# A change to a kernel

A Trainium2 kernel in Tile for eight cores. Each change is traced through the code before it is run; then its result is given, and at the end why.

## The inputs

From the reference program:

~~~python
D_MODEL = 1024
BATCH = 1
SEQ = 256
DEPTH = 1
DEC_BATCH = 1
DEC_SEQ = 1024
PAST_LEN = 256
GRID_W = 64
NA_HEADS = 8
NA_HEAD_DIM = D_MODEL // 16
NA_WIDTH = NA_HEADS * NA_HEAD_DIM
NA_KH = 8
NA_KW = 16
POOL_WINDOWS = (2, 4, 8, 16)
POOL_GROUPS = 4
POOL_WIDTH = D_MODEL // 4
POOL_GROUP_DIM = POOL_WIDTH // POOL_GROUPS
CONV_WIDTH = D_MODEL // 4
CONV_K = 31
N_BRANCH = 3
N_IN = 3 * NA_WIDTH + POOL_WIDTH + 2 * CONV_WIDTH + N_BRANCH * D_MODEL
FFN_HIDDEN = ((8 * D_MODEL + 3 * 256 - 1) // (3 * 256)) * 256
N_MOD = 6
EPS = 1e-6
NEG_INF = -1e30
kernel_name = "hybrid_na_pool_conv_prefix_dit_step"
_drawn_inputs = setup_float32
def setup_float32(seed: int = 0) -> dict:
    key = jax.random.key(0)
    ks = jax.random.split(key, 32)
    def nrm(k, shape, scale):
        return scale * jax.random.normal(k, shape, jnp.float32)
    D = D_MODEL
    kv_shape = (DEC_BATCH, DEPTH, PAST_LEN, NA_HEADS, NA_HEAD_DIM)
    return {
        "x_prompt": nrm(ks[0], (BATCH, SEQ, D), 1.0),
        "x_sample": nrm(ks[1], (DEC_BATCH, DEC_SEQ, D), 1.0),
        "cache_k": nrm(ks[2], kv_shape, 1.0),
        "cache_v": nrm(ks[3], kv_shape, 1.0),
        "c": nrm(ks[4], (DEC_BATCH, D), 1.0),
        "c_ctx": nrm(ks[5], (D,), 1.0),
        "w_mod": nrm(ks[6], (DEPTH, D, N_MOD * D), 0.5 * D ** -0.5),
        "b_mod": nrm(ks[7], (DEPTH, N_MOD * D), 0.02),
        "norm1_g": 1.0 + nrm(ks[8], (DEPTH, D), 0.05),
        "norm2_g": 1.0 + nrm(ks[9], (DEPTH, D), 0.05),
        "w_in": nrm(ks[10], (DEPTH, D, N_IN), D ** -0.5),
        "b_gate": nrm(ks[11], (DEPTH, N_BRANCH * D), 0.02),
        "rpb": nrm(ks[12], (DEPTH, NA_HEADS, 2 * NA_KH - 1, 2 * NA_KW - 1), 0.1),
        "w_oa": nrm(ks[13], (DEPTH, NA_WIDTH, D), NA_WIDTH ** -0.5),
        "w_pool": nrm(ks[14], (DEPTH, POOL_GROUPS, POOL_GROUP_DIM, POOL_GROUP_DIM), POOL_GROUP_DIM ** -0.5),
        "pool_scale": 1.0 + nrm(ks[15], (DEPTH, POOL_WIDTH), 0.05),
        "w_ob": nrm(ks[16], (DEPTH, POOL_WIDTH, D), POOL_WIDTH ** -0.5),
        "w_dw": nrm(ks[17], (DEPTH, CONV_K, CONV_WIDTH), CONV_K ** -0.5),
        "b_dw": nrm(ks[18], (DEPTH, CONV_WIDTH), 0.02),
        "conv_norm_g": 1.0 + nrm(ks[19], (DEPTH, CONV_WIDTH), 0.05),
        "conv_norm_b": nrm(ks[20], (DEPTH, CONV_WIDTH), 0.02),
        "w_oc": nrm(ks[21], (DEPTH, CONV_WIDTH, D), CONV_WIDTH ** -0.5),
        "w_out": nrm(ks[22], (DEPTH, D, D), D ** -0.5),
        "w_gu": nrm(ks[23], (DEPTH, D, 2 * FFN_HIDDEN), D ** -0.5),
        "w_down": nrm(ks[24], (DEPTH, FFN_HIDDEN, D), FFN_HIDDEN ** -0.5),
        "final_g": 1.0 + nrm(ks[25], (D,), 0.05),
    }
def setup_float32(seed=0):
    import zlib
    import numpy as np
    out = dict(_drawn_inputs(seed))
    spreads = {}
    factors = {'cache_k': 6.071,
     'cache_v': 5.044,
     'norm2_g': 3.706,
     'b_gate': 8.0,
     'rpb': 64.0,
     'pool_scale': 7.856,
     'b_dw': 8.0,
     'conv_norm_g': 8.0,
     'conv_norm_b': 33.991}
    for name, (base, spread) in spreads.items():
        noise = np.random.default_rng([zlib.crc32(name.encode()), seed]).standard_normal(out[name].shape)
        drawn = base * np.exp(spread * noise) if base else spread * noise
        out[name] = __import__('jax').numpy.asarray(drawn.astype(out[name].dtype))
    for name, factor in factors.items():
        out[name] = (out[name] * factor).astype(out[name].dtype)
    return out
def setup_inputs():
    return {k: jnp.asarray(v).astype(jnp.bfloat16) for k, v in setup_float32(0).items()}
~~~

## The kernel

This version passes the check below. Parts that the changes do not touch are left out, as marked.

~~~python
import numpy as np
from concourse import bass, mybir
from concourse.masks import make_identity
from concourse.replica_groups import (
    PhysicalAddress,
    get_dma_mask_from_physical,
    logical_to_physical_core_id,
)
from concourse.kernels.custom_comms.mesh import tile_mesh_allgather_device
BF = mybir.dt.bfloat16
F32 = mybir.dt.float32
ALU = mybir.AluOpType
AF = mybir.ActivationFunctionType
AX = mybir.AxisListType
GROUPS = [list(range(8))]
NEG = -1e30
NW = 21
def input_shard_spec():
    eight = ("core_a", "core_b", "hbm")
    return {
        "cache_k": (None, None, None, eight, None),
        "cache_v": (None, None, None, eight, None),
        "rpb": (None, eight, None, None),
    }
# ... lines 25 to 31 left out
    hm = np.ones((8, 128, 2), np.float32)
# ... lines 33 to 43 left out
def kernel(tc, ins, outs):
    nc = tc.nc
    V, S, G, T = nc.vector, nc.scalar, nc.gpsimd, nc.tensor
# ... lines 47 to 51 left out
    rpad_d = nc.dram_tensor("rpad_d", [15, 128], BF)
# ... lines 53 to 56 left out
    PE = mybir.EngineType.PE
    sync_dep = mybir.DependencyInfo(mybir.DependencyClass.Sync, mybir.DependencyReason.DATA)
    with tc.tile_pool(name="c", bufs=1) as cp, \
         tc.tile_pool(name="w", bufs=NW) as wpool, \
         tc.tile_pool(name="t", bufs=2) as tp, \
         tc.tile_pool(name="ps", bufs=1, space=bass.MemoryType.PSUM) as pp, \
         tc.manual_schedule(engines={PE, mybir.EngineType.Activation, mybir.EngineType.DVE, mybir.EngineType.SP}):
        def mm():
            return pp.tile([128, 512], F32, name="mm", tag="mm", bufs=3)
        def mmb():
            return pp.tile([128, 1024], BF, name="mmb", tag="mm", bufs=3)
        def mm2():
            return pp.tile([128, 1024], F32, name="sp", tag="sp", bufs=2)
        issued = []
        def wload(src, shape, after=None):
            t = wpool.tile(shape, BF, name="wt", tag="w")
            d = nc.sync.dma_start(out=t[:], in_=src)
            if len(issued) >= 3:
                tc.add_manual_dep(d.ins, issued[-3].ins.name, sync_dep, reason="queue depth")
            if after is not None:
                tc.add_manual_dep(d.ins, after.ins.name, sync_dep, reason="exchange first")
            issued.append(d)
            return t
        def win_tile(c0, after=None):
            return wload(w_in[:, c0:c0 + 256].rearrange("(k p) n -> p k n", p=128), [128, 8, 256], after)
        def all_to_all(out, src, name):
            with tc.collective(replica_groups=GROUPS, shared_outs=[out], sems=1, stream=name) as cc:
                inc = cc.remote_dma_broadcast_einops(out, src, remote_sem=cc.sems[0], rearrange="R P S F -> S P R F")
                cc.wait_inc(cc.sems[0], inc, acquire=[out])
                return cc.last_trigger
        cT = cp.tile([128, 2, 8], BF, name="cT")
        S.dma_start(out=cT[:, 0, :], in_=ins["c"][0].rearrange("(p j) -> p j", j=8))
        S.dma_start(out=cT[:, 1, :], in_=ins["c_ctx"][:].rearrange("(p j) -> p j", j=8))
        early = cp.tile([128, 8192], BF, name="early", tag="gat2")
        xl, junk, xn = (early[:, 1024 * i:1024 * i + 1024] for i in range(3))
        xnh, xh = (early[0:64, 1024 * i:1024 * i + 1024] for i in (3, 4))
        xnc = early[0:32, 5120:6144]
        hT = early[:, 6144:7936].rearrange("p (k n) -> p k n", k=8)
        wm1 = wload(wmod[:, bass.ds(pid * 256, 256)].rearrange("(p j) n -> p j n", j=8), [128, 8, 256])
        nc.sync.dma_start(out=xl, in_=xs_d[bass.ds(pid * 128, 128), :])
        xc32 = cp.tile([32, 1024], BF, name="xc32")
        nc.sync.dma_start(out=xc32[:], in_=xp_d[bass.ds(pid * 32, 32), :])
        wq = [win_tile(0)]
        for i, (src, off) in enumerate(((xp_d, (pid * 32 + 240) % 256), (xs_d, (pid * 128 + 1008) % 1024),
                                        (xp_d, (pid * 32 + 32) % 256), (xs_d, (pid * 128 + 128) % 1024))):
            nc.sync.dma_start(out=xh[16 * i:16 * i + 16, :], in_=src[bass.ds(off, 16), :])
        idb = cp.tile([128, 128], BF, name="idb")
        make_identity(nc, idb[:])
        mhalf = cp.tile([128, 1], F32, name="mhalf")
        V.memset(mhalf[:], -0.5)
        epsc = cp.tile([128, 1], F32, name="epsc")
        V.memset(epsc[:], 1e-6)
        warm = cp.tile([1, 1], F32, name="warm")
        S.activation(warm[:], epsc[0:1, :], AF.Tanh)
        o256 = cp.tile([128, 128], BF, name="o256")
        V.memset(o256[:], 1.0 / 256)
        o1024 = cp.tile([128, 128], BF, name="o1024")
        V.memset(o1024[:], 1.0 / 1024)
        onef = cp.tile([128, 128], F32, name="onef")
        V.memset(onef[:], 1.0)
        wbd = cp.tile([128, 2, 128], BF, name="wbd")
        V.memset(wbd[:], 0.0)
        rp = cp.tile([15, 128], BF, name="rp")
        V.memset(rp[:], 0.0)
        bb = cp.tile([128, 16, 64], BF, name="bb", tag="bb")
        V.memset(bb[:], 0.0)
        cth = cp.tile([128, 2, 8], F32, name="cth")
        S.activation(cth[:], cT[:], AF.Tanh, scale=0.5)
        vra = cp.tile([56, 128], BF, name="vra")
        S.dma_start(out=vra[0:8, :], in_=ins["norm1_g"][0].rearrange("(a p) -> a p", p=128))
        S.dma_start(out=vra[8:56, :], in_=ins["b_mod"][0].rearrange("(a p) -> a p", p=128))
        sT = cp.tile([128, 2, 8], BF, name="sT")
        V.scalar_tensor_tensor(sT[:], cth[:], 1.0, cT[:], op0=ALU.add, op1=ALU.mult)
        def heat(n):
            w_ = pp.tile([128, 8, 128], BF, name="heat", tag="pt")
            for i in range(n):
                T.transpose(w_[:, i % 8, :], idb[:], idb[:])
        recv = cp.tile([128, 8, 480], BF, name="recv", tag="recv")
        V.memset(recv[64:128, :, :], 0.0)
        heat(32)
        def norm1a(src, n, nm):
            ss = cp.tile([n, 1], F32, name="ss" + nm)
            S.activation(junk[0:n, :], src, AF.Square, accum_out=ss[:])
            return ss
        def norm1(src, dst, n, nm, ss=None):
            ss = norm1a(src, n, nm) if ss is None else ss
            V.tensor_scalar(ss[:], ss[:], 1.0 / 1024, 1e-6, op0=ALU.mult, op1=ALU.add)
            r = cp.tile([n, 1], F32, name="rs" + nm)
            pw_ = G.tensor_tensor(r[:], ss[:], mhalf[0:n, :], op=ALU.pow)
            V.tensor_scalar_mul(dst, src, r[:, 0:1])
            return pw_
        def modcols(wts, nb, name):
            ps = mm()
            for b in range(nb):
                for j in range(8):
                    T.matmul(ps[:, 2 * b:2 * b + 2], wts[b // 2][:, j, 128 * (b % 2):128 * (b % 2) + 128], sT[:, :, j],
                             start=(j == 0), stop=(j == 7))
            m = cp.tile([128, 2 * nb], F32, name=name)
            ev = V.tensor_scalar_mul(m[:], ps[:, 0:2 * nb], 0.5)
            al = cp.tile([128, 8, 2 * nb], F32, name=name + "a")
            tile_mesh_allgather_device(tc, al[:], m[:], "R p f -> S p R f", replica_groups=GROUPS, stream=name)
            return al[:].rearrange("p r (b q) -> p (r b) q", q=2), ev
        def two(v):
            return v.unsqueeze(2).to_broadcast((128, v.shape[1], 2))
        a1, ev1 = modcols([wm1], 2, "m1")
        norm1(xl, xn, 128, "l")
        pwc = norm1(xc32[:], xnc, 32, "c")
        ssh = norm1a(xh, 64, "h")
        vr = cp.tile([110, 128], BF, name="vr")
# ... lines 166 to 171 left out
        vdmas.append(G.dma_start(out=vr[40:102, :], in_=ins["w_dw"][0].rearrange("k (c p) -> (k c) p", p=128)))
        vdmas.append(G.dma_start(out=vr[102:110, :], in_=ins["final_g"][:].rearrange("(a p) -> a p", p=128)))
        for d in vdmas:
            tc.add_manual_dep(d.ins, pwc.ins.name, sync_dep, reason="later")
# ... lines 176 to 178 left out
        vta = cp.tile([128, 56], F32, name="vta")
        V.tensor_copy(vta[:], pva[:, 0:56])
        bmt = vta[:, 8:56]
        B1 = cp.tile([128, 8], F32, name="B1")
        V.scalar_tensor_tensor(B1[:], bmt[:, 8:16], 1.0, vta[:, 0:8], op0=ALU.add, op1=ALU.mult)
        wq.append(win_tile(256 * 1, ev1))
        hm = cp.tile([128, 2], F32, name="hm")
# ... lines 186 to 188 left out
        kcr = cp.tile([128, 2, 64], BF, name="kcr")
        nc.sync.dma_start(out=kcr[:], in_=ins["cache_k"][0, 0, :, 0, :].rearrange("(a p) d -> p a d", p=128))
        wq.append(win_tile(256 * 3))
        nc.sync.dma_start(out=rpad_d[:, :], in_=rp[:])
        neg = cp.tile([128, 192], F32, name="neg")
        nc.sync.dma_start(out=neg[:], in_=neg_d[:, :])
        wq.append(win_tile(256 * 4))
        vc = cp.tile([128, 2, 64], BF, name="vc")
        nc.sync.dma_start(out=vc[:], in_=ins["cache_v"][0, 0, :, 0, :].rearrange("(a p) d -> p a d", p=128))
        wq.append(win_tile(256 * 5))
        wc = {1: win_tile(1536 + 256)}
        skew = bass.AP(tensor=rpad_d[:, :].tensor, offset=0, ap=[[1, 64], [128, 15], [1, 64]])
        nc.sync.dma_start(out=bb[0:64, 0:15, :], in_=skew)
        nc.sync.dma_start(out=bb[64:128, 1:16, :], in_=skew)
        wc[2] = win_tile(1536 + 512)
        phs = []
        for k0 in (0, 4):
            ph = mmb()
            phs.append(ph)
            for k in range(k0, k0 + 4):
                T.transpose(ph[:, (k - k0) * 128:(k - k0) * 128 + 128], xn[:, 128 * k:128 * k + 128], idb[:])
        phc = mmb()
        for k in range(8):
            T.transpose(phc[:, 32 * k:32 * k + 32], xnc[:, 128 * k:128 * k + 128], idb[0:32, 0:32])
        heat(22)
        s1 = cp.tile([128, 8, 2], F32, name="s1")
        A1 = cp.tile([128, 8, 2], F32, name="A1")
        V.tensor_tensor(A1[:], a1[:, 8:16, :], two(vta[:, 0:8]), op=ALU.mult)
        V.tensor_tensor(A1[:], A1[:], two(B1[:]), op=ALU.add)
        V.tensor_tensor(s1[:], a1[:, 0:8, :], two(bmt[:, 0:8]), op=ALU.add)
        for k in range(4):
            a, b = (k, k + 4)
            o = 128 * k
            V.tensor_scalar(hT[:, a, 32:160], phs[0][:, o:o + 128], A1[:, a, 0:1], s1[:, a, 0:1], op0=ALU.mult, op1=ALU.add)
            S.activation(hT[:, b, 32:160], phs[1][:, o:o + 128], AF.Identity, scale=A1[:, b, 0:1], bias=s1[:, b, 0:1])
        hc = cp.tile([128, 8, 32], F32, name="hc", tag="th")
        V.tensor_tensor(hc[:], phc[:, 0:256].rearrange("p (k n) -> p k n", k=8), A1[:, :, 1:2].to_broadcast((128, 8, 32)), op=ALU.mult)
        V.tensor_tensor(hT[:, :, 160:192], hc[:], s1[:, :, 1:2].to_broadcast((128, 8, 32)), op=ALU.add)
        send = cp.tile([64, 8, 480], BF, name="send", tag="send")
        def qkv(t):
            ps = mm()
            pv2 = ps[:, 0:320].rearrange("p (b n) -> p b n", b=2)
            for b in range(2):
                for k in (0, 4, 1, 5, 2, 6, 3, 7):
                    T.matmul(pv2[:, b, :], wq[t][:, k, 128 * b:128 * b + 128], hT[:, k, 32:192], start=(k == 0), stop=(k == 7))
            h0 = 4 * (t % 2)
            o = 160 * (t // 2)
            for h in range(2):
                dst = send[:, h0 + h:h0 + h + 3:2, o:o + 160]
                s_ = pv2[64 * h:64 * h + 64, :, :]
                if t % 2:
                    ev = V.tensor_scalar_mul(dst, s_, 0.125) if t < 2 else V.tensor_copy(dst, s_)
                else:
                    ev = S.mul(dst, s_, 0.125) if t < 2 else S.copy(dst, s_)
            return ev
        norm1(xh, xnh, 64, "h", ssh)
        qkv(0)
        qkv(1)
        qkv(2)
        ph = mmb()
        phv = ph[:, 0:512].rearrange("p (k n) -> p k n", k=8)
        for k in range(8):
            T.transpose(phv[:, k, :], xnh[:, 128 * k:128 * k + 128], idb[0:64, 0:64])
        for i, c in enumerate((0, 16, 192, 208)):
            q = 1 - i % 2
            dst = hT[:, :, c:c + 16]
            V.tensor_tensor(dst, phv[:, :, 16 * i:16 * i + 16], A1[:, :, q:q + 1].to_broadcast((128, 8, 16)), op=ALU.mult)
            V.tensor_tensor(dst, dst, s1[:, :, q:q + 1].to_broadcast((128, 8, 16)), op=ALU.add)
        qkv(3)
        pv = mmb()
        T.transpose(pv[:, 0:110], vr[:, :], idb[0:110, 0:110])
        vt = cp.tile([128, 110], F32, name="vt")
        V.tensor_copy(vt[:], pv[:, 0:110])
        V.tensor_scalar_mul(vt[:, 8:32], vt[:, 8:32], 0.5)
        V.tensor_scalar_mul(vt[:, 34:38], vt[:, 34:38], 0.5)
        V.tensor_scalar_mul(vt[:, 40:102], vt[:, 40:102], 0.5)
        arena = cp.tile([128, 8192], BF, name="arena", tag="gat1")
        dg = arena[:, 0:3968].rearrange("p (k n) -> p k n", k=31)
        gt = arena[:, 4096:7936].rearrange("p (k n) -> p k n", k=24)
        for k0 in range(0, 31, 8):
            n = min(8, 31 - k0)
            G.tensor_tensor(dg[:, k0:k0 + n, :], idb[:].unsqueeze(1).to_broadcast((128, n, 128)),
                            vt[:, 41 + 2 * k0:40 + 2 * (k0 + n):2].unsqueeze(2).to_broadcast((128, n, 128)), op=ALU.mult)
        V.tensor_scalar_mul(hT[:, :, 0:32], hT[:, :, 0:32], hm[:, 0:1])
        V.tensor_scalar_mul(hT[:, :, 192:224], hT[:, :, 192:224], hm[:, 1:2])
        kcT = cp.tile([128, 256], BF, name="kcT")
        V.memset(kcT[64:128, :], 0.0)
        pk = mmb()
        for a in range(2):
            T.transpose(pk[0:64, 128 * a:128 * a + 128], kcr[:, a, :], idb[:])
        V.tensor_copy(kcT[0:64, :], pk[0:64, 0:256])
        qkv(4)
        sent = qkv(5)
        all_to_all(recv[0:64, :, :], send[:], "qkv")
        wc[0] = win_tile(1536, sent)
        gorder = [4, 5, 6, 7, 8, 9, 10, 11, 0, 1, 2, 3]
        wg = {t: win_tile(2304 + 256 * t) for t in gorder[:2]}
        for g in range(4):
            h = g % 2
            nc.sync.dma_start(out=wbd[64 * h:64 * h + 64, g // 2, 64 * h:64 * h + 64], in_=ins["w_pool"][0, g])
        rc = cp.tile([128, 2, 160], F32, name="rc")
        nc.sync.dma_start(out=rc[:], in_=rc_d[bass.ds(pid, 1), :, :, :].rearrange("o p c t -> (o p) c t"))
        wg.update({t: win_tile(2304 + 256 * t) for t in gorder[2:8]})
        wob = wload(ins["w_ob"][0].rearrange("(k p) n -> p k n", p=128), [128, 2, 1024])
        woc = wload(ins["w_oc"][0].rearrange("(k p) n -> p k n", p=128), [128, 2, 1024])
        for t in gorder[8:]:
            wg[t] = win_tile(2304 + 256 * t)
        wm2 = wload(wmod[:, bass.ds(pid * 512 + 2048, 256)].rearrange("(p j) n -> p j n", j=8), [128, 8, 256])
        wm3 = wload(wmod[:, bass.ds(pid * 512 + 2304, 256)].rearrange("(p j) n -> p j n", j=8), [128, 8, 256])
        woa = [wload(ins["w_oa"][0][256 * i:256 * i + 256, :].rearrange("(k p) n -> p k n", p=128), [128, 2, 1024]) for i in range(2)]
        wo = [wload(ins["w_out"][0][:, 256 * t:256 * t + 256].rearrange("(k p) n -> p k n", p=128), [128, 8, 256]) for t in range(4)]
        flip = cp.tile([128, 128], BF, name="flip")
        V.tensor_copy(flip[:], neg[:, 64:192])
        V.tensor_tensor(bb[:], bb[:], neg[:, 0:64].unsqueeze(1).to_broadcast((128, 16, 64)), op=ALU.add)
        bbi = cp.tile([128, 10, 64], BF, name="bbi")
        V.tensor_copy(bbi[:, 0:9, :], bb[:, 3:12, :])
# ... lines 305 to 307 left out
        def proj224(w):
            ps = mm()
            o = ps[:, 0:448].rearrange("p (b n) -> p b n", b=2)
            for b in range(2):
                for k in range(8):
                    T.matmul(o[:, b, :], w[:, k, 128 * b:128 * b + 128], hT[:, k, :], start=(k == 0), stop=(k == 7))
            return o
        segs = ((16, 0, 144), (208, 144, 16), (0, 160, 16), (160, 176, 48))
        ca = proj224(wc[1])
        cg = proj224(wc[2])
        th = cp.tile([128, 2, 224], F32, name="th", tag="th")
        S.activation(th[:], cg, AF.Tanh, scale=0.5)
        hw = cp.tile([128, 2, 224], BF, name="hw")
        for (a, o, n) in segs:
            V.scalar_tensor_tensor(hw[:, :, o:o + n], th[:, :, a:a + n], 1.0, ca[:, :, a:a + n], op0=ALU.add, op1=ALU.mult)
        kvo = cp.tile([32, 1024], BF, name="kvo", tag="kvo")
        def new_kv():
            pkv = mmb()
            for kind in range(2):
                for h in range(8):
                    o = 512 * kind + 64 * h
                    c = 160 * (kind + 1) + 128
                    T.transpose(pkv[0:32, o:o + 64], send[:, h, c:c + 32], idb[0:64, 0:64])
            S.copy(kvo[:], pkv[0:32, :])
        xT = cp.tile([128, 8, 160], BF, name="xT", tag="xT")
        def residual():
            for k0 in (0, 4):
                ph = mmb()
                for k in range(k0, k0 + 4):
                    o = (k - k0) * 160
                    cs = slice(128 * k, 128 * k + 128)
                    T.transpose(ph[:, o:o + 128], xl[:, cs], idb[:])
                    T.transpose(ph[:, o + 128:o + 160], xc32[:, cs], idb[0:32, 0:32])
                S.copy(xT[:, k0:k0 + 4, :].rearrange("p k n -> p (k n)"), ph[:, 0:640])
        def gate(t):
            ps = mm()
            for b in range(2):
                for k in range(8):
                    T.matmul(ps[:, 160 * b:160 * b + 160], wg[t][:, k, 128 * b:128 * b + 128], hT[:, k, 32:192], start=(k == 0), stop=(k == 7))
            for b in range(2):
                i = 2 * t + b
                S.activation(gt[:, i, :], ps[:, 160 * b:160 * b + 160], AF.Tanh, scale=0.5, bias=vt[:, 8 + i:9 + i])
        def pool_mix():
            s2 = cp.tile([128, 2, 224], F32, name="s2")
            G.tensor_tensor(s2[:, :, 0:223], pw[:, :, 0:223], pw[:, :, 1:224], op=ALU.add)
            s4 = cp.tile([128, 2, 224], F32, name="s4")
            G.tensor_tensor(s4[:, :, 0:221], s2[:, :, 0:221], s2[:, :, 2:223], op=ALU.add)
            s8 = cp.tile([128, 224], F32, name="s8")
            G.tensor_tensor(s8[:, 0:217], s4[:, 1, 0:217], s4[:, 1, 4:221], op=ALU.add)
            s16 = cp.tile([128, 224], F32, name="s16")
            G.tensor_tensor(s16[:, 0:209], s8[:, 0:209], s8[:, 8:217], op=ALU.add)
            po_ = cp.tile([128, 2, 160], F32, name="po_")
            for (o, n, c) in ((16, 128, 0), (176, 32, 128)):
                for g, w in enumerate((2, 4, 8, 16)):
                    ph = slice(64 * (g % 2), 64 * (g % 2) + 64)
                    i = o - w // 2
                    s_ = (s2[ph, 0, i:i + n], s4[ph, 0, i:i + n], s8[ph, i:i + n], s16[ph, i:i + n])[g]
                    G.tensor_tensor(po_[ph, g // 2, c:c + n], s_, rc[ph, g // 2, c:c + n], op=ALU.mult)
            pl = cp.tile([128, 2, 160], BF, name="pl")
            for (o, n, c) in ((16, 128, 0), (176, 32, 128)):
                G.tensor_tensor(pl[:, :, c:c + n], po_[:, :, c:c + n], pw[:, :, o:o + n], op=ALU.subtract)
            return pl
        acc = cp.tile([128, 2, 192], F32, name="acc")
        acc2 = cp.tile([128, 192], F32, name="acc2")
        def conv0(ks):
            for k in ks:
                a = acc2[:] if k % 2 else acc[:, 0, :]
                w = vt[:, 40 + 2 * k:41 + 2 * k]
                if k == 0:
                    V.tensor_scalar(a, hw[:, 0, 1:193], w, vt[:, 32:33], op0=ALU.mult, op1=ALU.add)
                elif k == 1:
                    V.tensor_scalar(a, hw[:, 0, 2:194], w, None, op0=ALU.mult)
                else:
                    V.scalar_tensor_tensor(a, hw[:, 0, k + 1:k + 193], w, a, op0=ALU.mult, op1=ALU.add)
                if k == 30:
                    V.tensor_tensor(acc[:, 0, :], acc[:, 0, :], acc2[:], op=ALU.add)
        def conv1():
            ps = mm()
            for k in range(31):
                T.matmul(ps[:, 0:192], dg[:, k, :], hw[:, 1, k + 1:k + 193], start=(k == 0), stop=(k == 30))
            S.activation(acc[:, 1, :], ps[:, 0:192], AF.Identity, bias=vt[:, 33:34])
        vtok = cp.tile([128, 10, 64], BF, name="vtok")
        vcx = cp.tile([128, 3, 256], BF, name="vcx")
# ... lines 391 to 398 left out
        osend = cp.tile([128, 8, 64], BF, name="osend")
        csend = cp.tile([32, 8, 64], BF, name="csend")
        def scores(r):
            sp = mm2()
            if r < 8:
                edge = r in (0, 1, 6, 7)
                j0 = (0, 0, 0, 1, 2, 3, 4, 4)[r]
                nl = 512 if edge else 640
                q = recv[:, r, 0:128]
                bias = bb[:, 2 * j0 - 2 * r + 7:2 * j0 - 2 * r + 15, :] if edge else bbi[:, 0:8, :]
                T.matmul(sp[:, nl:nl + 256], q, kcT[:], start=True, stop=True)
                T.matmul(sp[:, 0:512], q, recv[:, j0:j0 + 4, 160:288], start=True, stop=False)
                if not edge:
                    T.matmul(sp[:, 512:640], q, recv[:, j0 + 4, 160:288], start=True, stop=False)
                    T.matmul(sp[:, 512:640], flip[:], bbi[:, 8:10, :].rearrange("p a b -> p (a b)"), start=False, stop=True)
                T.matmul(sp[:, 0:512], flip[:], bias.rearrange("p a b -> p (a b)"), start=False, stop=True)
                n = nl + 256
                kb = [(128 * i, vtok[:, j0 + i, :]) for i in range(nl // 128)]
                kb += [(nl + 128 * i, vc[:, i, :]) for i in range(2)]
            else:
                a = r - 8
                n = 256
                T.matmul(sp[:, 0:256], vcx[:, 0, 128 * a:128 * a + 128], vcx[:, 1, :], start=True, stop=True)
                kb = [(128 * i, vtok[:, 8 + i, :]) for i in range(2)]
            mx = tp.tile([128, 1], F32, name="mx")
            V.tensor_reduce(mx[:], sp[:, 0:n], axis=AX.X, op=ALU.max, negate=True)
            p = tp.tile([128, 896], BF, name="p")
            sm = tp.tile([128, 1], F32, name="sm", bufs=3)
            S.activation(p[:, 0:n], sp[:, 0:n], AF.Exp, bias=mx[:], accum_out=sm[:])
            return r, p, sm, kb
        def turn(st):
            r, p, sm, kb = st
            pt = pp.tile([128, 8, 128], BF, name="pt", tag="pt")
            for i, (c, _) in enumerate(kb):
                T.transpose(pt[:, i, :], p[:, c:c + 128], idb[:])
            pts = tp.tile([128, 7, 128], BF, name="pts")
            nk = len(kb)
            S.copy(pts[:, 0:nk, :], pt[:, 0:nk, :])
            return r, pts, sm, kb
        def weigh(st):
            r, pts, sm, kb = st
            po = mm()
            for i, (c, v) in enumerate(kb):
                T.matmul(po[:, 0:64], pts[:, i, :], v, start=(i == 0), stop=(i == len(kb) - 1))
            ri = tp.tile([128, 1], F32, name="ri", bufs=3)
            V.reciprocal(ri[:], sm[:])
            if r < 8:
                return V.tensor_scalar_mul(osend[:, r, :], po[:, 0:64], ri[:])
            else:
                for i in range(4):
                    ps_ = slice(32 * i, 32 * i + 32)
                    V.tensor_scalar_mul(csend[:, 4 * (r - 8) + i, :], po[ps_, 0:64], ri[ps_, :])
        zb = cp.tile([128, 2, 160], BF, name="zb")
        def pool_out():
            ps = mm()
            for b in range(2):
                T.matmul(ps[:, 160 * b:160 * b + 160], wbd[:, b, :], pl[:, b, :], start=True, stop=True)
            for b in range(2):
                S.mul(zb[:, b, :], ps[:, 160 * b:160 * b + 160], vt[:, 38 + b:39 + b])
        hb = cp.tile([128, 2, 160], BF, name="hb")
        xc = cp.tile([128, 2, 160], F32, name="xc")
        xq = cp.tile([128, 2, 160], BF, name="xq")
        def conv_cast():
            S.copy(hb[:, :, 0:128], acc[:, :, 0:128])
            S.copy(hb[:, :, 128:160], acc[:, :, 160:192])
        def conv_mean():
            pmean = mm()
            for b in range(2):
                T.matmul(pmean[:, 0:160], o256[:], hb[:, b, :], start=(b == 0), stop=(b == 1))
            for (a, c, n) in ((0, 0, 128), (160, 128, 32)):
                V.tensor_tensor(xc[:, :, c:c + n], acc[:, :, a:a + n], pmean[:, c:c + n].unsqueeze(1).to_broadcast((128, 2, n)), op=ALU.subtract)
            S.activation(xq[:], xc[:], AF.Square)
        dl = cp.tile([128, 128], F32, name="dl")
        dc = cp.tile([32, 32], F32, name="dc")
        def conv_var():
            pvar = mm()
            for (q, c, n) in ((0, 0, 128), (1, 128, 32)):
                for b in range(2):
                    T.matmul(pvar[0:n, q:q + 1], xq[:, b, c:c + n], o256[:, 0:1], start=(b == 0), stop=(b == 1))
            for (q, n, d) in ((0, 128, dl), (1, 32, dc)):
                v = cp.tile([n, 1], F32, name=f"cv{q}")
                V.tensor_scalar(v[:], pvar[0:n, q:q + 1], 1e-6, None, op0=ALU.add)
                r = cp.tile([n, 1], F32, name=f"cr{q}")
                G.tensor_tensor(r[:], v[:], mhalf[0:n, :], op=ALU.pow)
                V.tensor_scalar_mul(d[:], idb[0:n, 0:n], r[:])
        sc = cp.tile([128, 2, 160], BF, name="sc")
        def conv_out():
            prv = mm()
            T.matmul(prv[:, 0:128], onef[:], dl[:], start=True, stop=True)
            T.matmul(prv[:, 128:160], onef[0:32, :], dc[:], start=True, stop=True)
            yn = cp.tile([128, 2, 160], F32, name="yn")
            tn = cp.tile([128, 2, 160], F32, name="tn")
            V.tensor_tensor(xc[:], xc[:], prv[:, 0:160].unsqueeze(1).to_broadcast((128, 2, 160)), op=ALU.mult)
            for b in range(2):
                V.tensor_scalar(yn[:, b, :], xc[:, b, :], vt[:, 34 + b:35 + b], vt[:, 36 + b:37 + b], op0=ALU.mult, op1=ALU.add)
            S.activation(tn[:], yn[:], AF.Tanh)
            V.scalar_tensor_tensor(sc[:], tn[:], 1.0, yn[:], op0=ALU.add, op1=ALU.mult)
        tbc = cp.tile([128, 8, 160], BF, name="tbc", tag="tbc")
        def pair(ps):
            return ps[:, 0:320].rearrange("p (m n) -> p m n", m=2)
        def side(b, m0):
            w, y = ((wob, zb), (woc, sc))[b]
            ps = mm()
            for m in (m0, m0 + 1):
                for k in range(2):
                    T.matmul(pair(ps)[:, m - m0, :], w[:, k, 128 * m:128 * m + 128], y[:, k, :], start=(k == 0), stop=(k == 1))
            g_ = gt[:, 8 + 8 * b + m0:10 + 8 * b + m0, :]
            if b == 0:
                V.scalar_tensor_tensor(tbc[:, m0:m0 + 2, :], g_, 1.0, pair(ps), op0=ALU.add, op1=ALU.mult)
            else:
                t3 = tp.tile([128, 2, 160], BF, name="t3", bufs=2)
                V.scalar_tensor_tensor(t3[:], g_, 1.0, pair(ps), op0=ALU.add, op1=ALU.mult)
                V.tensor_tensor(tbc[:, m0:m0 + 2, :], tbc[:, m0:m0 + 2, :], t3[:], op=ALU.add)
        hg1 = cp.tile([128, 8, 2], F32, name="hg1")
        s2_ = cp.tile([128, 8, 2], F32, name="s2_")
        A2 = cp.tile([128, 8, 2], F32, name="A2")
        g2 = cp.tile([128, 8, 2], F32, name="g2")
        def mod2(a2):
            V.tensor_tensor(hg1[:], a2[:, 0:8, :], two(bmt[:, 16:24]), op=ALU.add)
            V.tensor_tensor(s2_[:], a2[:, 8:16, :], two(bmt[:, 24:32]), op=ALU.add)
            V.tensor_tensor(A2[:], a2[:, 16:24, :], two(bmt[:, 32:40]), op=ALU.add)
            V.tensor_tensor(g2[:], a2[:, 24:32, :], two(bmt[:, 40:48]), op=ALU.add)
            V.tensor_scalar_mul(hg1[:], hg1[:], 0.5)
            V.scalar_tensor_tensor(A2[:], A2[:], 1.0, two(vt[:, 0:8]), op0=ALU.add, op1=ALU.mult)
        yrec = cp.tile([128, 8, 64], BF, name="yrec")
        crec = cp.tile([32, 8, 64], BF, name="crec")
        order = [8, 9, 0, 1, 2, 3, 4, 5, 6, 7]
        st = scores(order[0])
        prev = None
        for i, r in enumerate(order):
            nxt = scores(order[i + 1]) if i < 9 else None
            conv0(range(4 * i, min(31, 4 * i + 4)))
            if i == 0:
                pw = cp.tile([128, 2, 224], F32, name="pw")
                pin = proj224(wc[0])
                for (a, o, n) in segs:
                    S.copy(pw[:, :, o:o + n], pin[:, :, a:a + n])
                pl = pool_mix()
            if i == 2:
                conv1()
            if i == 5:
                pool_out()
            if i == 8:
                a2, _ = modcols([wm2, wm3], 4, "m2")
            if i < 8:
                gate(gorder[i])
            if prev is not None:
                weigh(prev)
            if i == 2:
                all_to_all(crec[:], csend[:], "oc")
            prev = turn(st)
            st = nxt
            if i == 8:
                conv_cast()
                gate(gorder[8])
        side(0, 0)
        side(0, 2)
        conv_mean()
        sent = weigh(prev)
        all_to_all(yrec[:], osend[:], "o")
        gate(gorder[9])
        conv_var()
        gate(gorder[10])
        side(0, 4)
        side(0, 6)
        conv_out()
        gate(gorder[11])
        residual()
        mod2(a2)
        for m0 in range(0, 8, 2):
            side(1, m0)
        chunks = ((0, 0, 64), (0, 64, 64), (1, 128, 32))
        dl2 = cp.tile([1, 1], F32, name="dl2")
        S.activation(dl2[:], gt[0:1, 7, 0:1], AF.Square)
        S.activation(dl2[:], dl2[:], AF.Sqrt)
        yT = cp.tile([128, 4, 160], BF, name="yT")
        def turn_ctx():
            py = mmb()
            for k in range(4):
                T.transpose(py[:, 32 * k:32 * k + 32], crec[:, 2 * k:2 * k + 2, :].rearrange("p h d -> p (h d)"), idb[0:32, 0:32])
            S.copy(yT[:, :, 128:160], py[:, 0:128].rearrange("p (k n) -> p k n", k=4))
        def turn_lat():
            for k0 in (0, 2):
                py = mmb()
                for k in (k0, k0 + 1):
                    T.transpose(py[:, 128 * (k - k0):128 * (k - k0) + 128], yrec[:, 2 * k:2 * k + 2, :].rearrange("p h d -> p (h d)"), idb[:])
                src = py[:, 0:256].rearrange("p (k n) -> p k n", k=2)
                if k0:
                    S.copy(yT[:, k0:k0 + 2, 0:128], src)
                else:
                    V.tensor_copy(yT[:, k0:k0 + 2, 0:128], src)
        mg = cp.tile([128, 8, 160], BF, name="mg", tag="mg")
        def merge(ci):
            q, c, n = chunks[ci]
            ps = mm()
            pv_ = ps[:, 0:8 * n].rearrange("p (m n) -> p m n", m=8)
            for m in range(8):
                for k in range(4):
                    T.matmul(pv_[:, m, :], woa[k // 2][:, k % 2, 128 * m:128 * m + 128], yT[:, k, c:c + n], start=(k == 0), stop=(k == 3))
            ta = tp.tile([128, 8, 64], BF, name="ta", bufs=2)
            V.scalar_tensor_tensor(ta[:, :, 0:n], gt[:, 0:8, c:c + n], 1.0, pv_, op0=ALU.add, op1=ALU.mult)
            V.tensor_tensor(mg[:, :, c:c + n], ta[:, :, 0:n], tbc[:, :, c:c + n], op=ALU.add)
        xm = cp.tile([128, 8, 160], F32, name="xm")
        sx = cp.tile([128, 2048], BF, name="sx", tag="send")
        xsq = sx[:, 0:1280].rearrange("p (m n) -> p m n", m=8)
        zrow = sx[0:1, 1280:1792]
        V.memset(zrow, 0.0)
        h2 = cp.tile([128, 8, 160], BF, name="h2")
        def wout(ci, h):
            q, c, n = chunks[ci]
            ps = mm()
            for m in range(4 * h, 4 * h + 4):
                for k in range(8):
                    T.matmul(ps[:, n * (m % 4):n * (m % 4) + n], wo[m // 2][:, k, 128 * (m % 2):128 * (m % 2) + 128], mg[:, k, c:c + n], start=(k == 0), stop=(k == 7))
            for m in range(4 * h, 4 * h + 4):
                V.scalar_tensor_tensor(xm[:, m, c:c + n], ps[:, n * (m % 4):n * (m % 4) + n], hg1[:, m, q:q + 1], xT[:, m, c:c + n], op0=ALU.mult, op1=ALU.add)
            S.activation(xsq[:, 4 * h:4 * h + 4, c:c + n], xm[:, 4 * h:4 * h + 4, c:c + n], AF.Square)
        def rstd(ci, nm):
            q, c, n = chunks[ci]
            pss = mm() if nm == "n2" else pp.tile([128, 512], F32, name="pss", tag="pt")
            for m in range(8):
                T.matmul(pss[0:n, 0:1], xsq[:, m, c:c + n], o1024[:, 0:1], start=(m == 0), stop=(m == 7))
            v = cp.tile([n, 1], F32, name=f"{nm}v{ci}")
            S.activation(v[:], pss[0:n, 0:1], AF.Sqrt, bias=epsc[0:n, :])
            r = cp.tile([n, 1], F32, name=f"{nm}r{ci}")
            V.reciprocal(r[:], v[:])
            return r
        def sumsq(ci):
            q, c, n = chunks[ci]
            r = rstd(ci, "n2")
            d = cp.tile([n, n], F32, name=f"n2d{ci}")
            V.tensor_scalar_mul(d[:], idb[0:n, 0:n], r[:])
            return d
        def norm2(ci, d):
            q, c, n = chunks[ci]
            pr = mm()
            T.matmul(pr[:, 0:n], onef[0:n, :], d[:], start=True, stop=True)
            for h in range(2):
                ms = slice(4 * h, 4 * h + 4)
                xr = tp.tile([128, 4, 64], F32, name="xr", bufs=2)
                V.tensor_tensor(xr[:, :, 0:n], xm[:, ms, c:c + n], pr[:, 0:n].unsqueeze(1).to_broadcast((128, 4, n)), op=ALU.mult)
                for m in range(4 * h, 4 * h + 4):
                    if m % 2:
                        V.tensor_scalar(h2[:, m, c:c + n], xr[:, m % 4, 0:n], A2[:, m, q:q + 1], s2_[:, m, q:q + 1], op0=ALU.mult, op1=ALU.add)
                    else:
                        S.activation(h2[:, m, c:c + n], xr[:, m % 4, 0:n], AF.Identity, scale=A2[:, m, q:q + 1], bias=s2_[:, m, q:q + 1])
        turn_ctx()
        new_kv()
        merge(2)
        turn_lat()
        wout(2, 0)
        merge(0)
        wout(2, 1)
        merge(1)
        d2 = sumsq(2)
        wout(0, 0)
        wout(0, 1)
        norm2(2, d2)
        wout(1, 0)
        d0 = sumsq(0)
        wout(1, 1)
        gu = cp.tile([128, 22, 160], BF, name="gu", tag="recv")
        wgu = ins["w_gu"][0]
        def ffn_mm(pab, ws, c, n):
            for (w, o) in ws:
                for b in range(2):
                    for k in range(8):
                        T.matmul(pab[:, o + 160 * b + c:o + 160 * b + c + n], w[:, k, 128 * b:128 * b + 128], h2[:, k, c:c + n], start=(k == 0), stop=(k == 7))
        def glu(t, pab):
            sl = tp.tile([128, 320], F32, name="sl")
            S.activation(sl[:], pab[:, 0:320], AF.Silu)
            V.tensor_tensor(gu[:, 2 * t:2 * t + 2, :].rearrange("p b n -> p (b n)"), sl[:], pab[:, 512:832], op=ALU.mult)
        ND = 3
        wd = []
        accs = []
        def open_acc():
            for _ in chunks:
                ps = mm()
                T.matmul(ps[:], zrow[:, 0:128], zrow, start=True, stop=False)
                accs.append(ps)
        def down(t, ci):
            q, c, n = chunks[ci]
            pv_ = accs[ci][:, 0:8 * n].rearrange("p (m n) -> p m n", m=8)
            for m in range(8):
                for k in range(2):
                    T.matmul(pv_[:, m, :], wd[t][:, k, 128 * m:128 * m + 128], gu[:, 2 * t + k, c:c + n],
                             start=False, stop=(t == 10 and m == 7 and k == 1))
        for t in range(11):
            wa = wload(wgu[:, 256 * t:256 * t + 256].rearrange("(k p) n -> p k n", p=128), [128, 8, 256], sent if t == 0 else None)
            wb = wload(wgu[:, 2816 + 256 * t:2816 + 256 * t + 256].rearrange("(k p) n -> p k n", p=128), [128, 8, 256])
            wd.append(wload(ins["w_down"][0][256 * t:256 * t + 256, :].rearrange("(k p) n -> p k n", p=128), [128, 2, 1024]))
# ... lines 690 to 718 left out
        xo = cp.tile([128, 8, 160], BF, name="xo", tag="mg")
        xg = cp.tile([128, 8, 160], BF, name="xg", tag="xT")
        def finish(ci):
            q, c, n = chunks[ci]
            for t in range(ND, 11):
                down(t, ci)
            pv_ = accs[ci][:, 0:8 * n].rearrange("p (m n) -> p m n", m=8)
            for h in range(2):
                ms = slice(4 * h, 4 * h + 4)
                for m in range(4):
                    V.scalar_tensor_tensor(xo[:, 4 * h + m, c:c + n], pv_[:, 4 * h + m, :], g2[:, 4 * h + m, q:q + 1], xm[:, 4 * h + m, c:c + n], op0=ALU.mult, op1=ALU.add)
                S.activation(xsq[:, ms, c:c + n], xo[:, ms, c:c + n], AF.Square)
                V.tensor_tensor(xg[:, ms, c:c + n], xo[:, ms, c:c + n], vt[:, 102 + 4 * h:106 + 4 * h].unsqueeze(2).to_broadcast((128, 4, n)), op=ALU.mult)
        def last(ci):
            q, c, n = chunks[ci]
            ss = rstd(ci, "n3")
            yo = cp.tile([n, 1024], BF, name=f"yo{ci}", tag=("yo", "bb", "tbc")[ci])
            for h in range(2):
                pt = pp.tile([128, 2048], BF, name="ptl", tag="sp", bufs=2)
# ... lines 738 to 751 left out
        ga = cp.tile([128, 8192], BF, name="ga", tag="gat2")
        gb = cp.tile([128, 4096], BF, name="gb", tag="gat1")
# ... lines 754 to 760 left out
        with tc.collective(replica_groups=GROUPS, shared_outs=[ga[:], gb[:]], sems=4, stream="out") as cc:
            for arm in tc.SwitchCoreId([mybir.EngineType.Pool, mybir.EngineType.SP]):
# ... lines 763 to 773 left out
                if rank == 0:
                    for i, (src, dst, n) in enumerate(parts):
                        cc.wait_inc(cc.sems[i], total, acquire=[dst])
                        if i == 0:
                            for kind in range(2):
# ... lines 779 to 786 left out
~~~

## The check

Each version is built for the chip and then run in the instruction-level simulator with its race detector on. The run must end, and the outputs must be finite and agree with the reference within bounds. A version can fail by a data race, a semaphore race, a deadlock, NaN or inf, wrong values, a read of memory that it has not written, or a refusal by the build. The simulator fills memory that was never written with NaN and refuses most reads of bytes that still belong to an earlier tile. Tile gives a tile its slot at its first write; tiles of one tag take their slots in the order in which the code first writes them, while other ready work may be reordered; a deadlock over slots is found when the kernel is built.

## Change 1, to the kernel above

~~~diff
--- before.py
+++ after.py
@@ -112,8 +112,6 @@
         V.memset(o256[:], 1.0 / 256)
         o1024 = cp.tile([128, 128], BF, name="o1024")
         V.memset(o1024[:], 1.0 / 1024)
-        onef = cp.tile([128, 128], F32, name="onef")
-        V.memset(onef[:], 1.0)
         wbd = cp.tile([128, 2, 128], BF, name="wbd")
         V.memset(wbd[:], 0.0)
         rp = cp.tile([15, 128], BF, name="rp")
@@ -236,15 +234,11 @@
             for h in range(2):
                 dst = send[:, h0 + h:h0 + h + 3:2, o:o + 160]
                 s_ = pv2[64 * h:64 * h + 64, :, :]
-                if t % 2:
-                    ev = V.tensor_scalar_mul(dst, s_, 0.125) if t < 2 else V.tensor_copy(dst, s_)
-                else:
-                    ev = S.mul(dst, s_, 0.125) if t < 2 else S.copy(dst, s_)
+                ev = S.mul(dst, s_, 0.125) if t < 2 else S.copy(dst, s_)
             return ev
         norm1(xh, xnh, 64, "h", ssh)
         qkv(0)
         qkv(1)
-        qkv(2)
         ph = mmb()
         phv = ph[:, 0:512].rearrange("p (k n) -> p k n", k=8)
         for k in range(8):
@@ -254,6 +248,9 @@
             dst = hT[:, :, c:c + 16]
             V.tensor_tensor(dst, phv[:, :, 16 * i:16 * i + 16], A1[:, :, q:q + 1].to_broadcast((128, 8, 16)), op=ALU.mult)
             V.tensor_tensor(dst, dst, s1[:, :, q:q + 1].to_broadcast((128, 8, 16)), op=ALU.add)
+        V.tensor_scalar_mul(hT[:, :, 0:32], hT[:, :, 0:32], hm[:, 0:1])
+        V.tensor_scalar_mul(hT[:, :, 192:224], hT[:, :, 192:224], hm[:, 1:2])
+        qkv(2)
         qkv(3)
         pv = mmb()
         T.transpose(pv[:, 0:110], vr[:, :], idb[0:110, 0:110])
@@ -269,8 +266,6 @@
             n = min(8, 31 - k0)
             G.tensor_tensor(dg[:, k0:k0 + n, :], idb[:].unsqueeze(1).to_broadcast((128, n, 128)),
                             vt[:, 41 + 2 * k0:40 + 2 * (k0 + n):2].unsqueeze(2).to_broadcast((128, n, 128)), op=ALU.mult)
-        V.tensor_scalar_mul(hT[:, :, 0:32], hT[:, :, 0:32], hm[:, 0:1])
-        V.tensor_scalar_mul(hT[:, :, 192:224], hT[:, :, 192:224], hm[:, 1:2])
         kcT = cp.tile([128, 256], BF, name="kcT")
         V.memset(kcT[64:128, :], 0.0)
         pk = mmb()
@@ -280,9 +275,10 @@
         qkv(4)
         sent = qkv(5)
         all_to_all(recv[0:64, :, :], send[:], "qkv")
-        wc[0] = win_tile(1536, sent)
         gorder = [4, 5, 6, 7, 8, 9, 10, 11, 0, 1, 2, 3]
-        wg = {t: win_tile(2304 + 256 * t) for t in gorder[:2]}
+        wg = {gorder[0]: win_tile(2304 + 256 * gorder[0], sent)}
+        wc[0] = win_tile(1536)
+        wg[gorder[1]] = win_tile(2304 + 256 * gorder[1])
         for g in range(4):
             h = g % 2
             nc.sync.dma_start(out=wbd[64 * h:64 * h + 64, g // 2, 64 * h:64 * h + 64], in_=ins["w_pool"][0, g])
@@ -468,27 +464,18 @@
             for (a, c, n) in ((0, 0, 128), (160, 128, 32)):
                 V.tensor_tensor(xc[:, :, c:c + n], acc[:, :, a:a + n], pmean[:, c:c + n].unsqueeze(1).to_broadcast((128, 2, n)), op=ALU.subtract)
             S.activation(xq[:], xc[:], AF.Square)
-        dl = cp.tile([128, 128], F32, name="dl")
-        dc = cp.tile([32, 32], F32, name="dc")
+        cr = cp.tile([128, 160], F32, name="cr")
         def conv_var():
             pvar = mm()
-            for (q, c, n) in ((0, 0, 128), (1, 128, 32)):
-                for b in range(2):
-                    T.matmul(pvar[0:n, q:q + 1], xq[:, b, c:c + n], o256[:, 0:1], start=(b == 0), stop=(b == 1))
-            for (q, n, d) in ((0, 128, dl), (1, 32, dc)):
-                v = cp.tile([n, 1], F32, name=f"cv{q}")
-                V.tensor_scalar(v[:], pvar[0:n, q:q + 1], 1e-6, None, op0=ALU.add)
-                r = cp.tile([n, 1], F32, name=f"cr{q}")
-                G.tensor_tensor(r[:], v[:], mhalf[0:n, :], op=ALU.pow)
-                V.tensor_scalar_mul(d[:], idb[0:n, 0:n], r[:])
+            for b in range(2):
+                T.matmul(pvar[:, 0:160], o256[:], xq[:, b, :], start=(b == 0), stop=(b == 1))
+            V.tensor_scalar(cr[:], pvar[:, 0:160], 1e-6, None, op0=ALU.add)
+            G.tensor_tensor(cr[:], cr[:], mhalf[:].to_broadcast((128, 160)), op=ALU.pow)
         sc = cp.tile([128, 2, 160], BF, name="sc")
         def conv_out():
-            prv = mm()
-            T.matmul(prv[:, 0:128], onef[:], dl[:], start=True, stop=True)
-            T.matmul(prv[:, 128:160], onef[0:32, :], dc[:], start=True, stop=True)
             yn = cp.tile([128, 2, 160], F32, name="yn")
             tn = cp.tile([128, 2, 160], F32, name="tn")
-            V.tensor_tensor(xc[:], xc[:], prv[:, 0:160].unsqueeze(1).to_broadcast((128, 2, 160)), op=ALU.mult)
+            V.tensor_tensor(xc[:], xc[:], cr[:].unsqueeze(1).to_broadcast((128, 2, 160)), op=ALU.mult)
             for b in range(2):
                 V.tensor_scalar(yn[:, b, :], xc[:, b, :], vt[:, 34 + b:35 + b], vt[:, 36 + b:37 + b], op0=ALU.mult, op1=ALU.add)
             S.activation(tn[:], yn[:], AF.Tanh)
@@ -527,46 +514,48 @@
         prev = None
         for i, r in enumerate(order):
             nxt = scores(order[i + 1]) if i < 9 else None
-            conv0(range(4 * i, min(31, 4 * i + 4)))
+            conv0(range(5 * i, min(31, 5 * i + 5)))
             if i == 0:
+                conv1()
+            if i == 8:
+                conv_mean()
+                a2, _ = modcols([wm2, wm3], 4, "m2")
+            if i == 6:
+                pool_out()
+            if 1 <= i <= 8:
+                gate(gorder[i - 1])
+            if i == 1:
                 pw = cp.tile([128, 2, 224], F32, name="pw")
                 pin = proj224(wc[0])
                 for (a, o, n) in segs:
                     S.copy(pw[:, :, o:o + n], pin[:, :, a:a + n])
                 pl = pool_mix()
-            if i == 2:
-                conv1()
-            if i == 5:
-                pool_out()
-            if i == 8:
-                a2, _ = modcols([wm2, wm3], 4, "m2")
-            if i < 8:
-                gate(gorder[i])
+            if i == 9:
+                side(0, 0)
+                conv_var()
             if prev is not None:
                 weigh(prev)
             if i == 2:
                 all_to_all(crec[:], csend[:], "oc")
             prev = turn(st)
             st = nxt
+            if i == 7:
+                conv_cast()
             if i == 8:
-                conv_cast()
                 gate(gorder[8])
-        side(0, 0)
         side(0, 2)
-        conv_mean()
+        side(0, 4)
         sent = weigh(prev)
         all_to_all(yrec[:], osend[:], "o")
+        conv_out()
+        side(0, 6)
         gate(gorder[9])
-        conv_var()
+        for m0 in range(0, 8, 2):
+            side(1, m0)
         gate(gorder[10])
-        side(0, 4)
-        side(0, 6)
-        conv_out()
+        mod2(a2)
         gate(gorder[11])
         residual()
-        mod2(a2)
-        for m0 in range(0, 8, 2):
-            side(1, m0)
         chunks = ((0, 0, 64), (0, 64, 64), (1, 128, 32))
         dl2 = cp.tile([1, 1], F32, name="dl2")
         S.activation(dl2[:], gt[0:1, 7, 0:1], AF.Square)
@@ -625,25 +614,25 @@
             return r
         def sumsq(ci):
             q, c, n = chunks[ci]
-            r = rstd(ci, "n2")
-            d = cp.tile([n, n], F32, name=f"n2d{ci}")
-            V.tensor_scalar_mul(d[:], idb[0:n, 0:n], r[:])
-            return d
+            pss = mm()
+            for m in range(8):
+                T.matmul(pss[:, 0:n], o1024[:], xsq[:, m, c:c + n], start=(m == 0), stop=(m == 7))
+            r = cp.tile([128, n], F32, name=f"n2r{ci}")
+            S.activation(r[:], pss[:, 0:n], AF.Sqrt, bias=epsc[:])
+            V.reciprocal(r[:], r[:])
+            return r
         def norm2(ci, d):
             q, c, n = chunks[ci]
-            pr = mm()
-            T.matmul(pr[:, 0:n], onef[0:n, :], d[:], start=True, stop=True)
             for h in range(2):
                 ms = slice(4 * h, 4 * h + 4)
                 xr = tp.tile([128, 4, 64], F32, name="xr", bufs=2)
-                V.tensor_tensor(xr[:, :, 0:n], xm[:, ms, c:c + n], pr[:, 0:n].unsqueeze(1).to_broadcast((128, 4, n)), op=ALU.mult)
+                V.tensor_tensor(xr[:, :, 0:n], xm[:, ms, c:c + n], d[:].unsqueeze(1).to_broadcast((128, 4, n)), op=ALU.mult)
                 for m in range(4 * h, 4 * h + 4):
                     if m % 2:
                         V.tensor_scalar(h2[:, m, c:c + n], xr[:, m % 4, 0:n], A2[:, m, q:q + 1], s2_[:, m, q:q + 1], op0=ALU.mult, op1=ALU.add)
                     else:
                         S.activation(h2[:, m, c:c + n], xr[:, m % 4, 0:n], AF.Identity, scale=A2[:, m, q:q + 1], bias=s2_[:, m, q:q + 1])
         turn_ctx()
-        new_kv()
         merge(2)
         turn_lat()
         wout(2, 0)
@@ -657,6 +646,7 @@
         wout(1, 0)
         d0 = sumsq(0)
         wout(1, 1)
+        new_kv()
         gu = cp.tile([128, 22, 160], BF, name="gu", tag="recv")
         wgu = ins["w_gu"][0]
         def ffn_mm(pab, ws, c, n):
~~~

### Trace

1. The hunks, in order.
 - H1: `onef` ([128,128] F32) is removed.
 - H2: in `qkv`, all evacuations of `ps` into `send` go to ScalarE; `qkv(2)` moves behind the halo writes of `hT`.
 - H3/H4: the two `hm` scalings of `hT[:, :, 0:32]` and `hT[:, :, 192:224]` move ahead of `qkv(2)`.
 - H5: tag "w" load order becomes wg[4], wc[0], wg[5]; the `sent` dependency moves to wg[4].
 - H6: `dl`, `dc`, `cv*`, `cr{q}` go; `cr` [128,160] F32 arrives; `conv_var` and `conv_out` broadcast through `o256`.
 - H7: the attention loop and its tail are reordered (`conv0` by fives, `conv1`, `pool_mix`, `conv_mean`, `side`, `gate`).
 - H8: `sumsq` returns `n2r{ci}` [128,n]; `norm2` reads it as `d`; `new_kv()` moves from after `turn_ctx()` to after `wout(1, 1)`. It touches `send`, `kvo` and a "mm" bank.

2. H1. Does any printed line still name `onef`? Its uses were `prv` in `conv_out` and `pr` in `norm2`; both are deleted. `rstd` uses `o1024[:, 0:1]`. No printed use survives (738 to 751 are left out, and they are unchanged).

3. H2 to H4. `qkv` reads `hT[:, k, 32:192]`. The halo writes go to columns 0, 16, 192 and 208, each 16 wide, so 0:32 and 192:224: disjoint from the projection columns. `hm` has its tile made before `kcr`, with its fill in lines 186 to 188, ahead of the new place. The first trip `qkv(0)` writes `send[:, 0:3:2, 0:160]` and `send[:, 1:4:2, 0:160]`; `qkv(5)` writes heads 4 to 7 at 320:480. The ranges are the same as before and only the engine changes. ScalarE may read PSUM at partition 64 and write SBUF. `sent` is the last ScalarE copy. Tile derives the waits from the accesses.

4. H5. Tag "w" has 21 slots, reused in the order of first writes. Loads up to `wc[2]`: wm1, wq[0], wq[1] and so on; the total before wg[4] is unchanged. The consumers follow the swap: at i=1 `gate(gorder[0])` reads wg[4] and then `proj224(wc[0])` runs. The third in the swapped group, wg[5], is read by `gate(gorder[1])` at i=2. So these three slots free in load order. The `after=sent` edge points from an SP load to a ScalarE copy that needs only earlier loads; no cycle.

5. H6. `pvar[:, 0:160]` is o256ᵀ·xq summed over two blocks: every output row holds the mean of 256 channels for each token. Bank use is 640 bytes. VectorE writes `cr` with +1e-6, GpSimd does pow with -0.5 in SBUF, both operands SBUF, `mhalf[:]` broadcast along the free axis. `xc` times `cr` per token matches the former `prv` product. `xq` is filled whole by `S.activation(xq[:], xc[:], AF.Square)`. Legal and equal in value.

6. H7, loop by hand. `conv0` at i=0 takes taps 0..4, at i=3 15..19, at i=6 30 only, adding `acc2`; at i=7 `range(35, 31)` is empty. `conv1` at i=0 fills `acc[:, 1, :]` from `dg`, written by GpSimd before the loop. `conv_cast` is at the end of i=7, after both; `conv_mean` at i=8 reads `hb`; `conv_var` at i=9 reads `xq`. `pool_mix` at i=1 gives `pl`, `pool_out` at i=6 gives `zb`, `side(0,0)` at i=9 reads `zb`. All in order.

7. H7, gates. `gate(gorder[i-1])` for i=1..8 does t=4..11, then gorder[8]=0 at i=8. `side(0, m0)` reads `gt[8+m0 : 10+m0]`, which is t=4..7. `side(1, m0)` reads `gt[16+m0 : 18+m0]`, t=8..11, and now runs before `gate(gorder[10])`; those t were gated by i=8. `merge` reads `gt[:, 0:8]`, t=0..3, the last of which is gorder[11]=3 before `residual()`. `conv_out` produces `sc` before `side(1, ..)`. `tbc` is written by b=0 for m0 = 0, 2, 4, 6 before b=1 adds. Closed.

8. H8, `sumsq`. `o1024` against `xsq[:, m, c:c+n]` over m=0..7 puts the mean on 128 rows; Sqrt with `epsc[:]`, reciprocal in place, then `d[:].unsqueeze(1)` to (128,4,n). Shapes are 64, 64, 32 and the value equals the former `pr`. No fault.

9. H8, `new_kv`. It reads `send` by `T.transpose(pkv[0:32, o:o + 64], send[:, h, c:c + 32], ...)`. Which tile shares that slot? `sx = cp.tile([128, 2048], BF, name="sx", tag="send")` in pool `cp` with `bufs=1`. So one slot serves both. Who writes `sx` first? `V.memset(zrow, 0.0)`, in code before `turn_ctx()`. The next writer is `S.activation(xsq[:, 4 * h:4 * h + 4, c:c + n], ...)` inside `wout`.

10. Question: can `sx` take the slot before `new_kv` has read `send`? A tile's release depends on all its accessors, so `sx`'s first write must wait for the 16 transposes of `new_kv`. In the version before, `new_kv` also stood behind the memset in code, but its transposes on TensorE followed only `turn_ctx`. They needed `send`, `idb` and a "mm" bank, and nothing from VectorE behind the memset. The memset stalled for a while and then went on.

11. The new order on TensorE, which `manual_schedule` holds in code order: `turn_ctx`, `merge(2)`, `turn_lat`, `wout(2,0)`, `merge(0)`, `wout(2,1)`, `merge(1)`, `sumsq(2)`, and so on to `wout(1,1)`, then `new_kv`. VectorE is held too: the memset, then the `ta` and `mg` operations of `merge(2)`.
 - The memset waits for the transposes of `new_kv`.
 - `V.tensor_tensor(mg[:, :, c:c + n], ...)` of `merge(2)` stands behind the memset.
 - The matmuls of `wout(2,0)` read `mg[:, k, c:c + n]` and wait for it.
 - The transposes of `new_kv` stand behind those matmuls.
 The ring is closed.

12. Does the ring depend on where the memset lands? Taking it out, `sumsq(2)` still has matmuls reading `xsq`, a part of `sx`. Those stand on TensorE before `new_kv`. `xsq` cannot be written until `send` is released, which needs `new_kv`. The same ring closes through ScalarE, so moving the memset would not open it.

13. Might the read instead meet `sx`'s bytes in place of `send`'s? That would require the slot to be handed over with a reader outstanding. The earlier order already had the reader behind the memset in code and passed, which agrees with a release counted over all accessors. So the wait, not a stale read, is the outcome.

14. Remaining: `kvo` is written only in `new_kv`, and `gu` takes tag "recv" after it; neither touches the ring. SBUF shrinks by `onef`, `dl`, `dc` and `n2d*` and grows by `cr` and the wider `n2r*`, close to even.

15. Weighing. Steps 2 to 8 close. Steps 9 to 12 give a circular wait over the single slot of tag "send", on every schedule, met while slots are allocated at build time. The forecast is a deadlock: `sx` waits for `send`, whose last reader now stands behind consumers of `sx`.

Verdict before the run: it deadlocks (chance of passing: 4 in 100).

### Result

The version deadlocked.

~~~text
concourse.bass_interp.DeadlockException: Deadlock detected!
Tile gb_3115 (needed by I-3117, InstRemoteDMABroadcastHostgenTriggerAnt from kernel.py::751) is waiting for a slot of tag 'gat1' of pool 'c' (bufs=1); all of that tag's slots are held by arena_453.
Tile sx_1427 (needed by I-1428, InstMemset from kernel.py::594) is waiting for a slot of tag 'send' of pool 'c' (bufs=1); all of that tag's slots are held by send_346.
Tile wt_2360 (needed by I-2361, InstDMACopy from kernel.py::73) is waiting for a slot of tag 'w' of pool 'w' (bufs=21); all of that tag's slots are held by wt_1835, wt_1837, wt_1839, wt_1841, wt_1843, wt_1845, wt_2138, wt_2140, wt_2142, wt_2228, wt_2230, wt_2232, wt_2318, wt_2320, wt_2322, wt_547, wt_549, wt_551, wt_553, wt_555, wt_557.
If the tiles on a line above must be live at the same time, raise bufs= for their tag or give some of them another tag.
Core 0, ins I-1470, InstTensorScalarPtr from kernel.py::588 deadlocked waiting for instruction I-1428, InstMemset from kernel.py::594 to start in instruction I-1470
Core 0, ins I-1471, InstTensorTensor from kernel.py::589 deadlocked waiting for instruction I-1470, InstTensorScalarPtr from kernel.py::588 to complete in instruction I-1471
Core 0, ins I-1475, InstTensorCopy from kernel.py::578 deadlocked waiting for instruction I-1471, InstTensorTensor from kernel.py::589 to start in instruction I-1475
Core 0, ins I-1481, InstMatmult from kernel.py::601 deadlocked waiting for instruction I-1471, InstTensorTensor from kernel.py::589 to complete in instruction I-1481
Core 0, ins I-1482, InstMatmult from kernel.py::601 deadlocked waiting for instruction I-1471, InstTensorTensor from kernel.py::589 to complete in instruction I-1482
Core 0, ins I-1482, InstMatmult from kernel.py::601 deadlocked waiting for instruction I-1481, InstMatmult from kernel.py::601 to start in instruction I-1482
[cut]
~~~

## Trying a fix

Steps 9 to 11 found it: I-1428 is the memset of `zrow`, sx_1427 waits for send_346, and I-1470, I-1471 and I-1481 are `ta`, `mg` and the `wout` matmul ahead of the late `new_kv()`. Its call must precede `wout(2, 0)`; the place after `turn_ctx()` needs no extra SBUF.

~~~diff
--- before.py
+++ after.py
@@ -634,4 +634,5 @@
                         S.activation(h2[:, m, c:c + n], xr[:, m % 4, 0:n], AF.Identity, scale=A2[:, m, q:q + 1], bias=s2_[:, m, q:q + 1])
         turn_ctx()
+        new_kv()
         merge(2)
         turn_lat()
@@ -647,5 +648,4 @@
         d0 = sumsq(0)
         wout(1, 1)
-        new_kv()
         gu = cp.tile([128, 22, 160], BF, name="gu", tag="recv")
         wgu = ins["w_gu"][0]
~~~

The sixteen transposes now need only `send`, `idb` and a bank of tag "mm", so `send` is released, the memset starts, and `mg` reaches `wout(2, 0)`. No tile is added; the printed tiles of the change take no more SBUF than those it removed. The waits on "w" and "gat1" should fall with the ring. A second fault could still hide in the reordered loop or in the broadcast statistics, but the recount of their readers and writers shows none. Chance of passing: 90 in 100.

The patched version passed the check.

The pass confirms that the late `new_kv()` closed the ring; it was a simulator run, and the patched version was not run on a chip. The patch cures the fault and gives up only the later place of `new_kv()`; the rest of change 1 stands. By the code, a tag of its own for `sx` would also part the two tiles, but at 4096 bytes more per partition this kernel would no longer fit in the about 208 KiB; no run tested that.

## Why change 1 failed

Tile's release rule decides the case: a tile gives up its slot only after all its accessors, and `send` and `sx` share the single slot of tag "send". The message agrees, since it still names `send` as the holder. Before the change, `new_kv()` stood on TensorE ahead of every matmul that needs `mg` or `xsq`, so its reads could finish while the memset waited. The deadlock is found at build time, so no program exists and nothing reaches a chip.

The trace in hindsight. The forecast of a deadlock was right. Step 11 decided it: its ring of memset, `mg`, `wout` and `new_kv` agrees with the message. Step 12's second closure through `xsq` and `sumsq(2)` holds in the code but was not run. One detail of step 4 is false: it says that the number of loads before wg[4] is unchanged, but `wc[0]` moved from before wg[4] to after it, so that number falls by one, and only the total through wg[5] is the same. The outcome does not turn on it.

Step 3 rested on left-out lines for the fill of `hm`, and step 2 on left-out lines for `onef`. The patched version keeps all of change 1 except the place of `new_kv()`, so its pass settles in the simulator the doubts of steps 2 to 8: the early `hm` scaling, the load order, the broadcasts through `o256` and `o1024`, and the reordered gates. No second fault showed.

To carry over. When a change moves a read or write of a tile whose slot is reused by a later tile of its tag, list what stands before the new place on that access's in-order engine, and check whether any of it depends on the later tile's first write, or on work queued behind that write.
